# A change to a kernel

A Trainium2 kernel in raw Bass. Each change is traced through the code before it is run; then its result is given, and at the end why.

## The inputs

From the reference program:

~~~python
D_MODEL = 2048
BATCH = 1
SEQ = 128
DEPTH = 1
DEC_BATCH = 1
DEC_SEQ = 512
PAST_LEN = 128
GRID_W = 64
DN_HEADS = 8
DN_DK = 128
DN_DV = 128
DN_CONV = 5
ML_HEADS = 4
ML_DK = 128
ML_DV = 256
CHUNK = 64
N_EXPERTS = 16
EC_CAPACITY = 2
D_EXPERT = 1024
N_MOD = 6
EPS = 1e-6
DN_QK = DN_HEADS * DN_DK
DN_V = DN_HEADS * DN_DV
ML_QK = ML_HEADS * ML_DK
ML_V = ML_HEADS * ML_DV
DN_CONV_CH = 2 * DN_QK + DN_V
IN_SIZES = (DN_QK, DN_QK, DN_V, DN_V, 2 * DN_HEADS, 2 * DN_HEADS,
            ML_QK, ML_QK, ML_V, ML_V, 2 * ML_HEADS, 2 * ML_HEADS,
            D_MODEL, D_MODEL)
D_IN = sum(IN_SIZES)
kernel_name = 'hybrid_deltanet_mlstm_ec_diffusion_step'
_drawn_inputs = setup_inputs
def setup_inputs(seed: int = 0) -> dict:
    key = jax.random.key(seed)
    ks = iter(jax.random.split(key, 40))
    f32 = jnp.float32
    D = D_MODEL
    def nrm(shape, scale):
        return jax.random.normal(next(ks), shape, f32) * scale
    def gain(shape):
        return 1.0 + nrm(shape, 0.02)
    dt = jnp.exp(jax.random.uniform(next(ks), (DEPTH, 2, DN_HEADS), f32, -6.9, -2.3))
    a_init = jax.random.uniform(next(ks), (DEPTH, 2, DN_HEADS), f32, 1.0, 16.0)
    f_bias = jax.random.uniform(next(ks), (DEPTH, 2, ML_HEADS), f32, 3.0, 6.0)
    return {
        'x_prompt': nrm((BATCH, SEQ, D), 1.0),
        'x_sample': nrm((DEC_BATCH, DEC_SEQ, D), 1.0),
        'state_dn': nrm((DEC_BATCH, DEPTH, 2, DN_HEADS, DN_DK, DN_DV), 0.1),
        'state_ml_c': nrm((DEC_BATCH, DEPTH, 2, ML_HEADS, ML_DK, ML_DV), 0.1),
        'state_ml_n': nrm((DEC_BATCH, DEPTH, 2, ML_HEADS, ML_DK), 0.1),
        'state_ml_m': nrm((DEC_BATCH, DEPTH, 2, ML_HEADS), 0.5),
        'c': nrm((DEC_BATCH, D), 1.0),
        'c_ctx': nrm((D,), 1.0),
        'w_mod': nrm((DEPTH, D, N_MOD * D), 0.5 * D ** -0.5),
        'b_mod': nrm((DEPTH, N_MOD * D), 0.02),
        'pre1_gain': gain((DEPTH, D)),
        'w_in': nrm((DEPTH, D, D_IN), D ** -0.5),
        'b_in': nrm((DEPTH, D_IN), 0.02),
        'dn_conv_w': nrm((DEPTH, DN_CONV, DN_CONV_CH), DN_CONV ** -0.5),
        'dn_a_log': jnp.log(a_init),
        'dn_dt_bias': dt + jnp.log(-jnp.expm1(-dt)),
        'dn_onorm': gain((DEPTH, DN_DV)),
        'ml_i_bias': nrm((DEPTH, 2, ML_HEADS), 0.1),
        'ml_f_bias': f_bias,
        'ml_onorm': gain((DEPTH, ML_HEADS, ML_DV)),
        'w_up_a': nrm((DEPTH, DN_V, D), DN_V ** -0.5),
        'w_up_b': nrm((DEPTH, ML_V, D), ML_V ** -0.5),
        'w_out': nrm((DEPTH, D, D), D ** -0.5),
        'post1_gain': gain((DEPTH, D)),
        'pre2_gain': gain((DEPTH, D)),
        'w_router': nrm((DEPTH, D, N_EXPERTS), D ** -0.5),
        'w_gate': nrm((DEPTH, N_EXPERTS, D, D_EXPERT), D ** -0.5),
        'w_up': nrm((DEPTH, N_EXPERTS, D, D_EXPERT), D ** -0.5),
        'w_down': nrm((DEPTH, N_EXPERTS, D_EXPERT, D), D_EXPERT ** -0.5),
        'post2_gain': gain((DEPTH, D)),
    }
def setup_inputs(seed=0):
    import zlib
    import numpy as np
    out = dict(_drawn_inputs(seed))
    spreads = {}
    factors = {'state_ml_c': 2.963,
     'state_ml_n': 4.22,
     'state_ml_m': 2.889,
     'ml_onorm': 4.866,
     'post1_gain': 3.479,
     'post2_gain': 8.0}
    for name, (base, spread) in spreads.items():
        noise = np.random.default_rng([zlib.crc32(name.encode()), seed]).standard_normal(out[name].shape)
        drawn = base * np.exp(spread * noise) if base else spread * noise
        out[name] = jnp.asarray(drawn.astype(out[name].dtype))
    for name, factor in factors.items():
        out[name] = (out[name] * factor).astype(out[name].dtype)
    return out
~~~

## The kernel

This version passes the check below. Parts that the changes do not touch are left out, as marked.

~~~python
from contextlib import ExitStack
import numpy as np
import concourse.bass as bass
from concourse import mybir
ALU = mybir.AluOpType
ACT = mybir.ActivationFunctionType
F32 = mybir.dt.float32
F32R = mybir.dt.float32r
BF16 = mybir.dt.bfloat16
U32 = mybir.dt.uint32
AX = mybir.AxisListType
P = 128
# ... lines 13 to 17 left out
GRID_W = 64
# ... lines 19 to 55 left out
class Bank:
    def __init__(self, tensor, filled, emptied, names):
        self.t, self.filled, self.emptied = tensor, filled, emptied
        self.before = {name: n for n, name in enumerate(names)}
    def wait_free(self, eng, step, fill):
        wait(eng, self.emptied, self.before[step, fill])
    def wait_filled(self, eng, step, fill):
        wait(eng, self.filled, self.before[step, fill] + 1)
    def wait_emptied(self, eng, step, fill):
        wait(eng, self.emptied, self.before[step, fill] + 1)
# ... lines 66 to 69 left out
        self.sem = sem
# ... lines 71 to 79 left out
def h4(ap):
    return ap.rearrange("p (h n) -> p h n", h=4)
# ... lines 82 to 85 left out
def rows_of_columns(pe, k, bank, columns4, d):
    for h in range(4):
        pe.matmul(bank[:, h * P:(h + 1) * P], columns4[:, h:h + 1].to_broadcast([P, P]), k.ident, start=(h == 0),
                  stop=False, is_transpose=True, skip_group_check=True)
    return pe.matmul(h4(bank[:]), k.ident_bf[:], all_heads(k.neg_bf[:, d, :]), start=False, stop=True,
# ... lines 91 to 95 left out
MOD_GROUPS = 6
# ... lines 97 to 127 left out
def phase_front(nc, k):
# ... lines 129 to 132 left out
    with ExitStack() as mem:
# ... lines 134 to 179 left out
        CUT = CHUNKS[0][1] - NP_TOK
# ... lines 181 to 203 left out
        bank = [[k.bank[2 * b], k.bank[2 * b + 1]] for b in range(2)]
# ... lines 205 to 218 left out
        with nc.Block() as block:
# ... lines 220 to 265 left out
            def _(pool):
# ... lines 267 to 272 left out
                for n in range(N_TILES - 2):
# ... lines 274 to 276 left out
                    elif n < T_MLQ:
                        pool.wait_ge(s["silu"], n + 2)
                    elif n < PAIR_TILE:
                        pool.wait_ge(s["evac"], n + 4)
                    elif n % 2 == 0:
# ... lines 282 to 293 left out
            def _(pe):
# ... lines 295 to 311 left out
                def turn_mod(g):
# ... lines 313 to 315 left out
                    for u in range(4):
                        mm = pe.transpose(mod_turn(g)[:, u * P:(u + 1) * P], rows[:, u * P:(u + 1) * P], k.ident)
                    mm.then_inc(s["mod_turned"], 1)
                def turn_x(kk):
                    if kk >= 2:
                        pe.wait_ge(s["h_affine"], kk - 1)
                    for t in range(TT):
                        out = x_prompt[kk % 2][:, 0:P] if t == 0 else x_sample[kk % 2][:, (t - 1) * P:t * P]
                        mm = pe.transpose(out, x_tok[:, t, kk * P:(kk + 1) * P], k.ident)
# ... lines 325 to 393 left out
                for o in range(QK_TILES + 1, N_CLASSIC):
# ... lines 395 to 397 left out
                    if o == T_MLQ + 1:
                        pe.wait_ge(s["gates_read"], 1)
                        pe.wait_ge(s["mod_stored"], 2)
                        for t in range(TT):
                            mm = pe.transpose(k.bank[6][:, t * 48:(t + 1) * 48], gm[:, t * P:(t + 1) * P],
                                              k.ident[0:48, 0:48])
                        mm.then_inc(s["gates_turned"], 1)
                for p in range(N_PAIRS):
# ... lines 406 to 427 left out
                    if p == VECTOR_PAIR + 1:
                        pe.wait_ge(s["vec_ready"], 1)
                        pe.transpose(k.bank[4][:, 0:P], k.vec[:].rearrange("p v c k -> p (v c k)"), k.ident
# ... lines 431 to 444 left out
            def _(act):
# ... lines 446 to 460 left out
                def copy_mod(g):
                    act.wait_ge(s["mod_used"], KT * (g + 1))
                    wait(act, s["mod_turned"], g)
                    for j in range(4):
                        cp = act.activation(rows[32 * j:32 * j + 2, :], mod_sum(g)[32 * j:32 * j + 2, :], ACT.Copy)
# ... lines 466 to 475 left out
                def high(o):
                    place = FRONT_PLACE["win", o]
                    wait_landed(act, place)
                    act.activation(w_hi[1 - o % 2][:].rearrange("p k n -> p (k n)"), ring[place % FRONT_SLOTS][:],
                                   ACT.Copy).then_inc(s["win_high"], 1)
# ... lines 481 to 526 left out
                def to_columns(out, banks, b, r0=0, r1=P):
                    out = out[r0:r1, NP_TOK:T].rearrange("p (c r) -> p r c", r=ROWS)
                    cut = CUT // GRID_W
                    for dst, src in ((out[:, 0:cut, :], banks[0][r0:r1, P:P + CUT]),
                                     (out[:, cut:ROWS, :], banks[1][r0:r1, 0:NS_TOK - CUT])):
# ... lines 532 to 543 left out
                def s_high(i, out, src):
                    act.wait_ge(s["s_sum"], i + 1)
                    act.activation(out, src, ACT.Copy).then_inc(s["s_high"], 1)
                def part_high(p, j):
# ... lines 548 to 554 left out
                    act.activation(part_hi[m % HI_SLOTS][:], part(p, j)[:], ACT.Copy).then_inc(s["part_high"], 1)
# ... lines 556 to 571 left out
                for p in range(N_PAIRS):
# ... lines 573 to 575 left out
                    act.activation(u2[:], bank_a[:, 0:HALF_T], ACT.Copy)
# ... lines 577 to 599 left out
            def _(dve):
# ... lines 601 to 696 left out
                def t_sum(p, j):
# ... lines 698 to 702 left out
                    elif j == T3:
                        dve.wait_ge(s["b22_in"], 16 * (p + 1))
                        combine(out, part(p, B22)[:], b12[:], ALU.subtract).then_inc(s["t_sum"], 1)
                    elif j == T2:
# ... lines 707 to 750 left out
                for p in range(N_PAIRS):
                    na, nb = PAIR_TILE + 2 * p, PAIR_TILE + 2 * p + 1
                    turned = na < T_MLQ + PERM_TILES
                    cut = CUT // GRID_W
# ... lines 755 to 767 left out
                    c21, c22 = ((columns_of(ob[b][:], cut, ROWS) if turned else ob[b][:, HALF_T:T]) for b in range(2))
# ... lines 769 to 793 left out
                    if turned:
                        dve.tensor_tensor(ob[0][:, 0:P], ob[0][:, 0:P], bank_a[:, 0:P], ALU.add)
                        c11 = columns_of(ob[0][:], 0, cut)
# ... lines 797 to 810 left out
                    if turned:
                        add_out(ob[1][:, 0:P], bank_d[:, 0:P], bias(nb), u2[:, 0:P])
                        made = add_out(columns_of(ob[1][:], 0, cut), grid(bank_d[:, P:HALF_T]), bias(nb),
# ... lines 814 to 824 left out
A_FILLS = [["kT", "G", "KK", *first] + [f"{x}{s}" for s in LEVELS[1:]] + ["XTend", "KS", "P", "O"]
           for x, first in (("Y", ["XY1"]), ("XT", []))]
FIRST_STEP, LAST_STEP = 0, TT - 1
FRESH = ("kT", "vT", "KK", "QK")
KEEP_V1, KEEP_KK1, KEEP_QK1, KEEP_V2, KEEP_QK2 = range(5)
def dn_left_out(q):
    return {FIRST_STEP: ("QS", "KS", *(FRESH if q % 2 else ())), 3: FRESH, LAST_STEP: (*FRESH, "S")}
B_FILLS = [["vT", "QK"] + [f"XY{s}" for s in LEVELS[1:]] + ["QS", "S"], ["vT", "QK", "QS", "S"]]
EARLY_HEADS = (3, 4)
def a_names(q):
    names = in_steps(A_FILLS[q % 2], dn_left_out(q))
    for step in EARLY_HEADS:
# ... lines 837 to 839 left out
def columns(ap, s, other, heads=P):
    if s == P // 2:
        return bass.AP(ap.tensor, ap.offset + (s if other else 0), [list(ap.ap[0]), [heads, 4], [1, s]])
    pair = [s, 2] if other else [3 * s, 2]
    return bass.AP(ap.tensor, ap.offset + (s if other else 0),
                   [list(ap.ap[0]), [heads, 4], [4 * s, P // (4 * s)], pair, [1, s]])
def phase_deltanet(nc, k):
    with ExitStack() as mem:
# ... lines 848 to 850 left out
            return [sb(f"{name}{q}", [P, 4, P]) for q in range(4)]
        staged = [sb(f"dn_staged{d}", [P, 24, P]) for d in range(2)]
        ktok, vtok, DT, sc = (quads(n) for n in ("ktok", "vtok", "decayT", "scoresT"))
        XT, KK, vn, vs = (quads(n) for n in ("XT", "keys_keys", "vnew", "vweighted"))
        NT = [sb(f"LT{p}", [P, 2, 4, P]) for p in range(2)]
        E, O = ([[sb(f"X_{n}{p}_{b}", [P, 4, P]) for b in range(2)] for p in range(2)] for n in ("even", "odd"))
        Y = [sb(f"Y{p}", [P, 4, P]) for p in range(2)]
        strip = [[sb(f"LT_level{s}_{p}", [P, 4, P]) for s in LEVELS] for p in range(2)]
        S = [[sb(f"S{'ps'[x]}{q}", [P, 4, P]) for q in range(4)] for x in range(2)]
        A = [Bank(k.bank[q], k.sem(f"dnA_filled{q}"), k.sem(f"dnA_emptied{q}"), a_names(q)) for q in range(4)]
        B = [Bank(k.bank[4 + q], k.sem(f"dnB_filled{q}"), k.sem(f"dnB_emptied{q}"), in_steps(B_FILLS[q % 2], dn_left_out(q))) for q in range(4)]
        landed = [k.sem(f"dn_landed{d}") for d in range(2)]
        v_landed = [k.sem(f"dn_v_landed{d}") for d in range(2)]
        used = [k.sem(f"dn_stage_used{d}") for d in range(2)]
        zeroed, state_in, prompt_done, state_out = (k.sem(n) for n in ("dn_zeroed", "dn_state_in", "dn_prompt_done",
                                                                       "dn_state_out"))
        QUADS = [(q, q % 2, 4 * (q // 2)) for q in range(4)]
        x24, e24, l24, gg = (mem.enter_context(nc.sbuf_tensor(n, [P, TT, 24], F32)) for n in (
            "gate_x", "gate_e", "gate_l", "gate_gg"))
# ... lines 870 to 875 stand in the diff
        spilled, v_back, kk_back, qk_back = (k.sem("dn_" + n) for n in ("spilled", "v_back", "kk_back", "qk_back"))
        SPILLED = {1: 16 * 12, 2: 16 * 20}
        def keys_of(step, q):
            return (q - q % 2, q, q, q ^ 1, q)[step]
        def tile_at(step, d):
            return step if d == 0 or step == 0 else TT - step
        def values_of(step, q):
            return q - q % 2 if step == FIRST_STEP else q
        def cut(eng, p, n):
            s = LEVELS[n]
            both = NT[p][:]
            lower_upper = bass.AP(both.tensor, both.offset, [list(both.ap[0]), [P, 4], [2 * s, P // (2 * s)],
                                                             [4 * P + s, 2], [1, s]])
            cells = dict(b=P // (2 * s), two=2)
            mask = k.level(n).rearrange("p (b two s) -> p b two s", **cells).unsqueeze(1)
            return eng.tensor_tensor(strip[p][n][:].rearrange("p h (b two s) -> p h b two s", **cells), lower_upper,
                                     mask.to_broadcast([P, 4, P // (2 * s), 2, s]), ALU.mult)
        def steps(eng, body):
            for step in range(TT):
                body(step, (step, (TT - step) % TT), min(step, 1))
        with nc.Block() as block:
            @block.sync
            def _(sp):
# ... lines 899 to 928 left out
                for q in range(4):
                    A[q].wait_emptied(sp, 1, "KK")
                    keep(KEEP_KK1, q, KK)
# ... lines 932 to 946 left out
                for q in range(4):
                    A[q].wait_filled(sp, 2, "O")
                    bring(KEEP_QK2, q, vn, qk_back)
                for p in range(2):
                    sp.wait_ge(LT_made[p], 4)
                for q in range(4):
                    bring(KEEP_KK1, q, KK, kk_back)
# ... lines 954 to 956 left out
                    bring(KEEP_V1, q, vtok, v_back)
                for q in range(4):
                    A[q].wait_filled(sp, 3, "O")
                    bring(KEEP_QK1, q, vn, qk_back)
                sp.wait_ge(k.rows_out, 16)
                sp.wait_ge(k.last_stored, 32)
                sp.wait_ge(prompt_done, 4)
                for q, d, h0 in QUADS:
                    sp.dma_start(k.o_sdn[d, h0:h0 + 4].rearrange("h p n -> p h n"), S[0][q][:]
                                 ).then_inc(state_out, 16)
                sp.wait_ge(state_out, 64)
            @block.gpsimd
            def _(pool):
                pool.memset(k.o_dn[:], 0.0)
                for q in range(4):
                    pool.memset(S[0][q][:], 0.0)
                pool.drain().then_inc(zeroed, 1)
                def strips_of(step, tiles, _):
# ... lines 975 to 981 stand in the diff
            def _(pe):
                def fill(bank, step, name, args, width=P):
                    bank.wait_free(pe, step, name)
                    for h in range(4):
                        terms = args(h)
                        for n, (lhs, rhs) in enumerate(terms):
                            mm = pe.matmul(bank.t[:, h * width:(h + 1) * width], lhs, rhs, start=(n == 0),
                                           stop=(n == len(terms) - 1))
                    mm.then_inc(bank.filled, 1)
                def turn(bank, step, name, src):
                    bank.wait_free(pe, step, name)
                    for h in range(4):
                        mm = pe.transpose(bank.t[:, h * P:(h + 1) * P], src(h), k.ident)
                    mm.then_inc(bank.filled, 1)
                def wait_rows(step, d, arrived):
                    pe.wait_ge(arrived[0 if step == FIRST_STEP else d], 16 if step == FIRST_STEP else 16 * (step + 1 - d))
                def queries_state(step, q, d, h0, x):
                    fill(B[q], step, "QS", lambda h: [(staged[d][:, h0 + h, :], S[x][q][:, h, :])])
# ... lines 1000 to 1004 left out
                def body(step, tiles, x):
                    read = (staged[0], staged[0]) if step == FIRST_STEP else staged
# ... lines 1007 to 1012 left out
                        turn(B[q], step, "vT", lambda h: read[d][:, 16 + h0 + h, :])
                    if step == FIRST_STEP:
                        pe.wait_ge(bf, 3)
                    if step not in EARLY_HEADS:
                        decay_rows(step)
                    for q, d, h0 in fresh:
                        fill(A[q], step, "KK", lambda h: [(kh(h), kh(h))])
                    for q, d, h0 in fresh:
                        fill(B[q], step, "QK", lambda h: [(kh(h), read[d][:, h0 + h, :])])
                    for p in range(2):
                        pe.wait_ge(first_strip[p], step + 1)
                        turn(A[2 * p], step, "XY1", lambda h: strip[p][0][:, h, :])
                    if not fresh:
                        for q, d, h0 in QUADS[1::2]:
                            wait_rows(step, d, landed)
                            queries_state(step, q, d, h0, x)
                    for n, s in enumerate(LEVELS[1:], 1):
                        c = (n + 1) % 2
                        for p in range(2):
# ... lines 1032 to 1037 stand in the diff
                            turn(A[2 * p + 1], step, f"XT{s}", lambda h: O[p][c][:, h, :])
                        for p in range(2):
                            A[2 * p].wait_emptied(pe, step, f"Y{s}")
                            A[2 * p + 1].wait_emptied(pe, step, f"XT{s}")
                            fill(B[2 * p], step, f"XY{s}", lambda h: [(XT[2 * p][:, h, :], Y[p][:, h, :])])
                    for q, d, h0 in QUADS:
                        p = q // 2
                        pe.wait_ge(even_ready[p], step * 7 + 7) if d == 0 else B[2 * p].wait_emptied(pe, step, "XY64")
                        pe.wait_ge(carried[p], step * 6 + 6)
                        turn(A[q], step, "XTend", lambda h: (E, O)[d][p][0][:, h, :])
                    if step + 1 in EARLY_HEADS:
                        decay_rows(step + 1)
                    pe.wait_ge(zeroed, 1) if x == 0 else pe.wait_ge(state_in, 64)
                    if step > FIRST_STEP:
                        for q, d, h0 in QUADS:
                            if fresh or d == 0:
                                queries_state(step, q, d, h0, x)
                            fill(A[q], step, "KS", lambda h: [(staged[d][:, 8 + h0 + h, :], S[x][q][:, h, :])])
                    for q, d, h0 in QUADS:
                        if step > FIRST_STEP:
# ... lines 1058 to 1064 left out
                    for q, d, h0 in QUADS:
                        fill(A[q], step, "O", lambda h: [(sc[q][:, h, :], vn[q][:, h, :])])
                        if step < LAST_STEP:
                            keys = ktok[keys_of(step, q)]
                            fill(B[q], step, "S", lambda h: [(keys[:, h, :], vs[q][:, h, :])])
# ... lines 1070 to 1076 left out
            def _(act):
# ... lines 1078 to 1085 left out
                act.activation(k.eG[:], k.G[:], ACT.Exp)
                act.activation(k.wS[:], k.wS[:], ACT.Exp)
                act.activation(k.eT[:], k.g_tot[:], ACT.Exp)
                act.drain().then_inc(ba, 1)
                def decays(step):
                    for q, d, h0 in QUADS:
                        A[q].wait_filled(act, step, "G")
                        for h in range(4):
                            c = d * 8 + h0 + h
                            ex = act.activation(DT[q][:, h, :], A[q].t[:, h * P:(h + 1) * P], ACT.Exp,
                                                bias=col(k.nG[:], tile_at(step, d), c, c + 1))
                        ex.then_inc(A[q].emptied, 1)
                def body(step, tiles, x):
                    fresh = {0: QUADS[0::2], 1: QUADS, 2: QUADS}.get(step, ())
                    for q, d, h0 in fresh:
                        A[q].wait_filled(act, step, "kT")
                        act.activation(ktok[q][:], h4(A[q].t[:]), ACT.Copy).then_inc(A[q].emptied, 1)
                        B[q].wait_filled(act, step, "vT")
                        act.activation(vtok[q][:], h4(B[q].t[:]), ACT.Copy).then_inc(B[q].emptied, 1)
# ... lines 1105 to 1111 stand in the diff
                        act.activation(vn[q][:], h4(B[q].t[:]), ACT.Copy).then_inc(B[q].emptied, 1)
                    for n, s in enumerate(LEVELS[1:], 1):
                        for p in range(2):
                            A[2 * p].wait_filled(act, step, f"Y{s}")
                            act.activation(Y[p][:], h4(A[2 * p].t[:]), ACT.Copy).then_inc(A[2 * p].emptied, 1)
                            A[2 * p + 1].wait_filled(act, step, f"XT{s}")
                            act.activation(XT[2 * p][:], h4(A[2 * p + 1].t[:]), ACT.Copy
                                           ).then_inc(A[2 * p + 1].emptied, 1)
                            b = n % 2
                            act.activation(columns(E[p][b][:], s, True), columns(O[p][1 - b][:], s, True), ACT.Copy)
                            act.activation(columns(O[p][b][:], s, False), columns(O[p][1 - b][:], s, False), ACT.Copy
                                           ).then_inc(carried[p], 1)
                    for q, d, h0 in QUADS:
                        A[q].wait_filled(act, step, "XTend")
                        act.activation(XT[q][:], h4(A[q].t[:]), ACT.Copy).then_inc(A[q].emptied, 1)
                    if step + 1 in EARLY_HEADS:
                        decays(step + 1)
                    if step in SPILLED:
                        act.wait_ge(spilled, SPILLED[step])
                    for q, d, h0 in QUADS:
                        A[q].wait_filled(act, step, "P")
                        for h in range(4):
                            c = d * 8 + h0 + h
                            ex = act.activation(vn[q][:, h, :], A[q].t[:, h * P:(h + 1) * P], ACT.Copy,
                                                scale=col(k.beta[:], tiles[d], c, c + 1))
                            if step < LAST_STEP:
# ... lines 1138 to 1143 stand in the diff
                dve.tensor_tensor(x24[:, :, 0:16], k.gates[:, :, 16:32], all_heads(k.rowp[:, R_DT:R_DT + 16], TT),
                                  ALU.add)
                dve.scalar_tensor_tensor(out=x24[:, :, 16:24], in0=k.gates[:, :, 40:48], scalar=-1.0,
                                         in1=all_heads(k.rowp[:, R_FB:R_FB + 8], TT), op0=ALU.mult, op1=ALU.subtract)
                dve.drain()
                dve.scalar_tensor_tensor(out=e24[:], in0=x24[:], scalar=-1.0, in1=x24[:], op0=ALU.mult, op1=ALU.min
                                         ).then_inc(bf, 1)
                dve.tensor_copy(k.ident_bf[:], k.ident)
                for d in range(2):
                    dve.tensor_copy(k.neg_bf[:, d, :], k.neg[d])
                dve.tensor_tensor(k.ci[:], k.gates[:, :, 32:40], all_heads(k.rowp[:, R_IB:R_IB + 8], TT), ALU.add)
                dve.wait_ge(ba, 1)
                dve.scalar_tensor_tensor(out=gg[:], in0=x24[:], scalar=0.0, in1=l24[:], op0=ALU.max, op1=ALU.add)
                dve.drain()
                dve.scalar_tensor_tensor(out=gg[:, :, 0:16], in0=gg[:, :, 0:16], scalar=-1.0,
                                         in1=all_heads(al[:], TT), op0=ALU.mult, op1=ALU.mult)
                dve.tensor_scalar(gg[:, :, 16:24], gg[:, :, 16:24], -1.0, None, ALU.mult)
                dve.drain().then_inc(bf, 1)
                dve.wait_ge(bp, 1)
# ... lines 1163 to 1166 left out
                dve.tensor_copy(k.g_tot[:], cum[2][:, :, 0:16])
                dve.tensor_copy(k.b_tot[:], cum[2][:, :, 16:24])
                dve.drain()
                dve.tensor_scalar(k.nG[:], k.G[:], -1.0, None, ALU.mult)
                dve.tensor_tensor(k.wS[:], k.g_tot[:], k.G[:], ALU.subtract)
                dve.tensor_tensor(k.ci[:], k.ci[:], k.b_ml[:], ALU.subtract)
                dve.drain().then_inc(bf, 1)
                dve.wait_ge(ba, 2)
                dve.tensor_scalar(k.neg_eG[:], k.eG[:], -1.0, None, ALU.mult)
                dve.tensor_tensor(k.bw[:], k.beta[:], k.wS[:], ALU.mult)
                dve.drain()
                dve.wait_ge(zeroed, 1)
                def carry(p, n):
                    s, b = LEVELS[n], n % 2
                    old, heads = (k.ident, 0) if n == 0 else (O[p][1 - b][:], P)
                    dve.tensor_copy(columns(E[p][b][:], s, True), columns(old, s, True, heads))
                    dve.tensor_copy(columns(O[p][b][:], s, False), columns(old, s, False, heads))
                def triangles(step, p):
                    for q, d, h0 in QUADS[2 * p:2 * p + 2]:
# ... lines 1186 to 1195 stand in the diff
                        for h in range(4):
                            c = d * 8 + h0 + h
                            op = dve.scalar_tensor_tensor(
                                out=NT[p][:, 1 - d, h, :], in0=keys[:, h, :],
                                scalar=col(k.beta[:], tile_at(step, d), c, c + 1), in1=DT[q][:, h, :],
                                op0=ALU.mult, op1=ALU.mult)
# ... lines 1202 to 1208 stand in the diff
                    bank.wait_filled(dve, step, f"XY{s}")
                    old, heads = (k.ident, 0) if n == 0 else (E[p][1 - b][:], P)
                    product = bank.t[:]
                    if n > 0:
                        dve.wait_ge(carried[p], step * 6 + n)
                    dve.tensor_tensor(columns(E[p][b][:], s, False), columns(old, s, False, heads),
                                      columns(product, s, False), ALU.subtract).then_inc(even_ready[p], 1)
                    dve.tensor_tensor(columns(O[p][b][:], s, True), columns(old, s, True, heads),
                                      columns(product, s, True), ALU.subtract).then_inc(bank.emptied, 1)
                def body(step, tiles, x):
# ... lines 1219 to 1236 stand in the diff
                                op = dve.tensor_tensor(sc[q][:], h4(B[q - d].t[:]), DT[q][:], ALU.mult)
                                if d == 1:
                                    op.then_inc(B[q - 1].emptied, 1)
                        if step > FIRST_STEP and n == 2:
                            for q, d, h0 in QUADS:
                                if step < 3:
                                    B[q].wait_emptied(dve, step, "QK")
                                else:
                                    dve.wait_ge(qk_back, 64 * (step - 2))
                                dve.tensor_tensor(sc[q][:], vn[q][:], DT[q][:], ALU.mult)
                    if step > FIRST_STEP:
                        for q, d, h0 in QUADS:
                            B[q].wait_filled(dve, step, "QS")
                            for h in range(4):
                                c = d * 8 + h0 + h
                                o = col(k.o_dn[:], tiles[d], (h0 + h) * P, (h0 + h + 1) * P)
                                op = dve.scalar_tensor_tensor(out=o, in0=B[q].t[:, h * P:(h + 1) * P],
                                                              scalar=col(k.eG[:], tiles[d], c, c + 1), in1=o,
                                                              op0=ALU.mult, op1=ALU.add)
                            op.then_inc(B[q].emptied, 1)
                            A[q].wait_filled(dve, step, "KS")
                            if step < 3:
                                dve.wait_ge(spilled, SPILLED[step])
                            else:
                                dve.wait_ge(v_back, 64 * (step - 2))
                            for h in range(4):
                                c = d * 8 + h0 + h
                                op = dve.scalar_tensor_tensor(out=vtok[q][:, h, :], in0=A[q].t[:, h * P:(h + 1) * P],
                                                              scalar=col(k.neg_eG[:], tiles[d], c, c + 1),
                                                              in1=vtok[q][:, h, :], op0=ALU.mult, op1=ALU.add)
                            op.then_inc(A[q].emptied, 1)
                    dve.drain()
# ... lines 1269 to 1274 stand in the diff
                            dve.drain()
                        o = col(k.o_dn[:], tiles[d], h0 * P, (h0 + 4) * P)
                        dve.tensor_tensor(o, o, A[q].t[:], ALU.add).then_inc(A[q].emptied, 1)
                        if step < LAST_STEP:
                            B[q].wait_filled(dve, step, "S")
                            for h in range(4):
                                c = d * 8 + h0 + h
                                op = dve.scalar_tensor_tensor(out=S[x][q][:, h, :], in0=S[x][q][:, h, :],
                                                              scalar=col(k.eT[:], tiles[d], c, c + 1),
                                                              in1=B[q].t[:, h * P:(h + 1) * P], op0=ALU.mult,
                                                              op1=ALU.add)
                            op.then_inc(B[q].emptied, 1)
                    dve.drain()
                    if x == 0:
                        dve.sem_inc(prompt_done, 4)
                steps(dve, body)
M_FILLS = {"A": ["kT", "QK", "NP1", "NP3"], "B": ["v01", "NQ0", "NQ2", "S0", "S2"],
           "C": ["v23", "NQ1", "NQ3", "S1", "S3"], "D": ["Cbc", "Mbc", "NP0", "NP2"]}
ML_LEFT_OUT = {FIRST_STEP: [f"NQ{h}" for h in range(4)], LAST_STEP: ["kT"] + [f"S{h}" for h in range(4)]}
def phase_mlstm(nc, k):
    DA = DV_ML + 1
    with ExitStack() as mem:
# ... lines 1297 to 1304 left out
        S = [dirs(f"C{'ps'[x]}", [P, 4, DA]) for x in range(2)]
# ... lines 1306 to 1309 left out
        bank = [{f: Bank(k.bank[4 * d + n], k.sem(f"ml{f}_filled{d}"), k.sem(f"ml{f}_emptied{d}"), in_steps(M_FILLS[f], ML_LEFT_OUT))
                 for n, f in enumerate("ABCD")} for d in range(2)]
# ... lines 1312 to 1327 left out
        with nc.Block() as block:
# ... lines 1329 to 1366 left out
            def _(pe):
                def body(step, tiles, x, buf, loads):
                    staged = staged2[buf] if step > FIRST_STEP else (k.ml_first, k.ml_first)
# ... lines 1370 to 1385 left out
                    for d in range(2):
                        b = bank[d]
                        if step == FIRST_STEP:
# ... lines 1389 to 1391 left out
                        if step < LAST_STEP:
                            b["A"].wait_free(pe, step, "kT")
                            for h in range(4):
                                mm = pe.transpose(b["A"].t[:, h * P:(h + 1) * P], staged[d][:, 4 + h, :], k.ident)
                            mm.then_inc(b["A"].filled, 1)
                        for n, f in enumerate("BC"):
                            b[f].wait_free(pe, step, ("v01", "v23")[n])
                            for j in range(4):
                                mm = pe.transpose(b[f].t[:, j * P:(j + 1) * P], staged[d][:, 8 + 4 * n + j, :], k.ident)
# ... lines 1401 to 1411 left out
                    if step > FIRST_STEP:
# ... lines 1413 to 1422 left out
                    for h in range(4):
                        for d in range(2):
                            within(d, h)
                            if h < 2 and step > FIRST_STEP:
# ... lines 1427 to 1437 left out
            def _(act):
                def output(step, d, h):
# ... lines 1440 to 1442 left out
                    op = act.activation(o, nu[step % 2][d][:, h, 0:DV_ML], ACT.Copy,
# ... lines 1444 to 1446 left out
                def body(step, tiles, x, buf, loads):
                    for d in range(2):
                        b = bank[d]
                        if step < LAST_STEP:
                            b["A"].wait_filled(act, step, "kT")
                            wait(act, s[d]["kw"], step)
                            act.activation(ktok[d][:], h4(b["A"].t[:]), ACT.Copy).then_inc(b["A"].emptied, 1)
                        for n, f in enumerate("BC"):
                            b[f].wait_filled(act, step, ("v01", "v23")[n])
                            act.activation(vtok[d][:, 2 * n:2 * n + 2, 0:DV_ML],
                                           b[f].t[:].rearrange("p (h n) -> p h n", h=2), ACT.Copy
                                           ).then_inc(b[f].emptied, 1)
                    for d in range(2):
                        b = bank[d]
                        b["D"].wait_filled(act, step, "Mbc")
                        act.activation(nMl[d][:].unsqueeze(2), h4(b["D"].t[:])[:, :, END[d]:END[d] + 1], ACT.Copy)
# ... lines 1463 to 1465 left out
                        act.drain().then_inc(b["D"].emptied, 1)
                    for d in range(2):
                        act.wait_ge(s[d]["enm"], step + 1)
                        if step > FIRST_STEP:
# ... lines 1470 to 1472 left out
                    for h in range(4):
                        for d in range(2):
                            if step > FIRST_STEP:
                                fq = "BC"[h % 2]
                                bank[d][fq].wait_filled(act, step, f"NQ{h}")
                                act.activation(nu[step % 2][d][:, h, :], bank[d][fq].t[:, 0:DA], ACT.Copy,
                                               scale=inter[d][:, h:h + 1]).then_inc(bank[d][fq].emptied, 1)
# ... lines 1480 to 1493 left out
            def _(dve):
# ... lines 1495 to 1523 left out
                def body(step, tiles, x):
                    for d in range(2):
                        b = bank[d]
                        b["D"].wait_filled(dve, step, "Cbc")
                        dve.tensor_reduce(mx[d][:], h4(b["D"].t[:]), AX.X, ALU.max).then_inc(b["D"].emptied, 1)
# ... lines 1529 to 1539 left out
                    for d in range(2):
# ... lines 1541 to 1543 left out
                        dve.scalar_tensor_tensor(out=PT[d][:], in0=h4(b["A"].t[:]), scalar=K_SCALE, in1=ET[d][:],
                                                 op0=ALU.mult, op1=ALU.mult).then_inc(b["A"].emptied, 1)
# ... lines 1546 to 1550 left out
                    for h in range(4):
                        for d in range(2):
# ... lines 1553 to 1555 left out
                            if step == FIRST_STEP:
                                dve.tensor_copy(this[:, h, :], b[fp].t[:, 0:DA]).then_inc(b[fp].emptied, 1)
                            else:
                                b[fq].wait_emptied(dve, step, f"NQ{h}")
                                dve.tensor_tensor(this[:, h, :], this[:, h, :], b[fp].t[:, 0:DA], ALU.add
                                                  ).then_inc(b[fp].emptied, 1)
# ... lines 1562 to 1572 left out
                    for h in range(4 if step < LAST_STEP else 0):
                        for d in range(2):
                            f = bank[d]["BC"[h % 2]]
                            f.wait_filled(dve, step, f"S{h}")
                            dve.scalar_tensor_tensor(out=S[x][d][:, h, :], in0=S[x][d][:, h, :],
                                                     scalar=carry[d][:, h:h + 1], in1=f.t[:, 0:DA],
                                                     op0=ALU.mult, op1=ALU.add).then_inc(f.emptied, 1)
# ... lines 1580 to 1591 left out
def phase_branch_outputs(nc, k):
    with ExitStack() as mem:
# ... lines 1594 to 1605 left out
        with nc.Block() as block:
# ... lines 1607 to 1619 left out
            def _(act):
# ... lines 1621 to 1626 left out
                for n in range(2):
                    act.wait_ge(k.merge_landed[n], 16)
                    act.activation(k.merge_hi[n][:], k.merge_ring[:, n], ACT.Copy).then_inc(first_high, 1)
                act.wait_ge(ml_rs_made, 1)
                for t in range(TT):
                    for h in range(H_ML):
                        v = k.o_ml[:, t, h * DV_ML:(h + 1) * DV_ML]
                        op = act.activation(v, v, ACT.Copy, scale=ml_rs[:, t, h:h + 1])
                    op.then_inc(ml_scaled, 1)
            @block.vector
            def _(dve):
# ... lines 1638 to 1640 left out
                def gate(b, t):
                    y, g = ((k.yaT, k.z_gate), (k.ybT, k.mo_gate))[b]
                    for half in range(2):
                        dve.wait_ge(turned, 2 * TT * b + 2 * t + half + 1)
                        src, cs = h4(bank(b, t, half)[:]), slice(4 * half, 4 * half + 4)
# ... lines 1646 to 1669 left out
            def _(pe):
                for b, (o, scaled) in enumerate(((k.o_dn, dn_scaled), (k.o_ml, ml_scaled))):
                    for t in range(TT):
                        pe.wait_ge(scaled, t + 1)
                        for half in range(2):
# ... lines 1675 to 1677 left out
                            for j in range(4):
                                c = 4 * half + j
                                mm = pe.transpose(bank(b, t, half)[:, j * P:(j + 1) * P], o[:, t, c * P:(c + 1) * P],
                                                  k.ident)
# ... lines 1682 to 1689 left out
def phase_merge(nc, k):
    def overlay(stack, specs):
        return [stack.enter_context(nc.sbuf_tensor(n, shape, dt)) for n, shape, dt in specs]
    with ExitStack() as mem:
# ... lines 1694 to 1744 left out
        with nc.Block() as block:
# ... lines 1746 to 1789 left out
            def _(pe):
# ... lines 1791 to 1830 left out
                def turn_h(t):
                    for b in range(4):
# ... lines 1833 to 1835 left out
                        for j in range(4):
                            kk = 4 * b + j
                            mm = pe.transpose(k.bank[4 + b][:, j * P:(j + 1) * P], y2[:, t, kk * P:(kk + 1) * P], k.ident)
# ... lines 1839 to 1847 left out
                def turn_logits(group):
                    pe.wait_ge(s["logits_copied"], group + 1)
                    for t in GROUPS[group]:
                        mm = pe.transpose(back_bank(group)[:, t * N_EXP:(t + 1) * N_EXP], logT[:, t * P:(t + 1) * P],
                                          k.ident[0:N_EXP, 0:N_EXP])
                    mm.then_inc(s["logits_back"], 1)
                def turn_affinities(group):
                    pe.wait_ge(s["aff"], group + 1)
                    for t in GROUPS[group]:
                        out = k.bank[2][0:N_EXP, 0:P] if t == 0 else k.bank[3][0:N_EXP, (t - 1) * P:t * P]
                        mm = pe.transpose(out, aff[:, t, :], k.ident)
# ... lines 1859 to 1880 left out
                pe.transpose(k.bank[0][0:CAP, 0:N_EXP], val[:], k.ident[0:N_EXP, 0:N_EXP])
                pe.transpose(k.bank[0][0:CAP, N_EXP:2 * N_EXP], indf[:], k.ident[0:N_EXP, 0:N_EXP]
                             ).then_inc(s["choice_turned"], 1)
            @block.scalar
            def _(act):
                def high(n):
# ... lines 1887 to 1889 left out
                    act.activation(w_hi[n % 2][:], slot(n), ACT.Copy).then_inc(s["w_high"], 1)
                def split(kk, part):
                    lo, hi = PARTS[part]
                    return act.activation(y_hi[part][:, kk, :], y[:, kk, lo:hi], ACT.Copy)
                def evict(c, t):
# ... lines 1895 to 1903 left out
                    act.activation(y2[:, t, 512 * c:512 * (c + 1)], fill_bank(f)[:], ACT.Copy)
# ... lines 1905 to 1915 left out
                def copy_turned(t):
                    for b in range(4):
# ... lines 1918 to 1920 left out
                        act.activation(hT[t % 2][:, 4 * b:4 * b + 4, :], h4(k.bank[4 + b][:]), ACT.Copy
                                       ).then_inc(s["copied"], 1)
                def copy_logits(group):
                    a, b = GROUPS[group][0], GROUPS[group][-1] + 1
                    act.wait_ge(s["logits"], b)
                    act.activation(logT[:, a * P:b * P], k.bank[group][0:N_EXP, 0:(b - a) * P], ACT.Copy
                                   ).then_inc(s["logits_copied"], 1)
                def high_expert(n):
                    act.wait_ge(k.expert_landed[n], 16)
                    act.activation(first_hi[n][:], h4(k.expert_ring[:, n]), ACT.Copy).then_inc(k.we_high, 1)
# ... lines 1931 to 2142 left out
def phase_experts(nc, k):
# ... lines 2144 to 2147 left out
    with ExitStack() as mem:
# ... lines 2149 to 2180 left out
        with nc.Block() as block:
# ... lines 2182 to 2219 left out
            def _(pe):
                def turn_x(i, b, r):
# ... lines 2222 to 2226 left out
                    for j in range(4):
                        kk = 4 * r + j
                        mm = pe.transpose(x_bank(0 if first else 1, r)[:, j * P:j * P + CAP], xe[b % 2][:, kk * P:(kk + 1) * P],
                                          k.ident[0:CAP, 0:CAP])
                    mm.then_inc(s["xe_turned"], 1)
                def turn_hidden(i, b, c):
                    pe.wait_ge(s["hidden"], i * 4 + (2 * b + c + 3))
                    pe.wait_ge(s["h_lowed"], i * 4 + (2 * b + c + 1))
                    for f in range(4):
                        mm = pe.transpose(h_bank[:, f * P:f * P + CAP], hr[:, f * P:(f + 1) * P],
                                          k.ident[0:CAP, 0:CAP])
# ... lines 2238 to 2287 left out
            def _(act):
                def high(n):
# ... lines 2290 to 2292 left out
                    act.activation(w_hi[n % NSPLIT][:], w[:, n % NSLOT].rearrange("p (k n) -> p k n", n=HALF), ACT.Copy
                                   ).then_inc(s["we_high"], 1)
                def x_high(e, r):
                    act.wait_ge(s["xe_turned"], 4 * e + r + 1)
                    act.activation(x_hi[:, 4 * r:4 * r + 4, :], h4(x_bank(e, r)[:])[:, :, 0:CAP], ACT.Copy
# ... lines 2298 to 2302 left out
                def hidden_high(e, c):
                    act.wait_ge(s["h_turned"], 2 * e + c + 2)
                    act.activation(h_hi[:, 4 * c:4 * c + 4, :], h4(h_bank[:])[:, :, 0:CAP], ACT.Copy
                                   ).then_inc(s["h_high"], 1)
                def gated(e, c):
# ... lines 2308 to 2310 left out
                    act.activation(ye[e % 2][:, c * 512:(c + 1) * 512], down_bank[c][0:CAP, :], ACT.Copy,
# ... lines 2312 to 2341 left out
            def _(dve):
# ... lines 2343 to 2350 left out
                def x_low(e, r):
                    dve.wait_ge(s["x_high"], 4 * e + r + 1)
                    dve.tensor_tensor(x_lo[:, 4 * r:4 * r + 4, :], h4(x_bank(e, r)[:])[:, :, 0:CAP],
# ... lines 2354 to 2359 left out
                def hidden_low(e, c):
                    dve.wait_ge(s["h_high"], 2 * e + c + 1)
                    dve.tensor_tensor(h_lo[:, 4 * c:4 * c + 4, :], h4(h_bank[:])[:, :, 0:CAP],
# ... lines 2363 to 2402 left out
def build(nc, ins, outs):
    with ExitStack() as ctx:
# ... lines 2405 to 2417 left out
        k.bank = [ctx.enter_context(nc.psum_tensor(f"bank{b}", [P, 512], F32)) for b in range(8)]
# ... lines 2419 to 2426 left out
        k.ident = k.const[:, C_ID:C_ID + P]
# ... lines 2428 to 2433 left out
        with ExitStack() as front:
            k.gates = sb(front, "gates", [P, TT, 48])
            with ExitStack() as split:
                _, k.h_lo_sum = (split.enter_context(nc.sbuf_tensor(n, [P, 2, KT, T // 2], F32, side="right"))
# ... lines 2438 to 2489 left out
def mod_tiles(w):
    halves = w.reshape(KT, P, MOD_GROUPS, 2, 1024)[:, :, 0:2].transpose(3, 0, 1, 2, 4)
    whole = w.reshape(KT, P, MOD_GROUPS, D)[:, :, 2:].transpose(2, 0, 1, 3)
    return np.concatenate([halves.reshape(-1, P, D), whole.reshape(-1, P, D)])
# ... lines 2494 to 2548 left out
~~~

## The check

Each version is built for the chip and then run in the instruction-level simulator with its race detector on. The run must end, and the outputs must be finite and agree with the reference within bounds. A version can fail by a data race, a semaphore race, a deadlock, NaN or inf, wrong values, a read of memory that it has not written, or a refusal by the build. The simulator fills memory that was never written with NaN and refuses most reads of bytes that still belong to an earlier tile.

## Change 1, to the kernel above

~~~diff
--- before.py
+++ after.py
@@ -870,6 +870,7 @@
         al = sb("gate_al", [P, 16])
         bf, ba, bp = (k.sem(n) for n in ("gates_by_vector", "gates_by_scalar", "gates_by_tensor"))
         gate_bank = k.bank[7]
+        base_ready = [k.sem(f"dn_base_ready{p}") for p in range(2)]
         first_strip, strips, even_ready, carried, LT_made = (
             [k.sem(f"dn_{n}{p}") for p in range(2)] for n in ("first_strip", "strips", "even_ready", "carried",
                                                               "LT_made"))
@@ -975,7 +976,7 @@
                     for n in range(1, len(LEVELS)):
                         for p in range(2):
                             if n == 1:
-                                pool.wait_ge(LT_made[p], step + 1)
+                                pool.wait_ge(first_strip[p], step + 1)
                             cut(pool, p, n).then_inc(strips[p], 1)
                 steps(pool, strips_of)
             @block.tensor
@@ -1032,6 +1033,8 @@
                             pe.wait_ge(even_ready[p], step * 7 + n)
                             if n > 1:
                                 pe.wait_ge(carried[p], step * 6 + (n - 1))
+                            elif step in EARLY_HEADS:
+                                pe.wait_ge(base_ready[p], step - 2)
                             pe.wait_ge(strips[p], step * 6 + n)
                             fill(A[2 * p], step, f"Y{s}", lambda h: [(strip[p][n][:, h, :], E[p][c][:, h, :])])
                             (A if n == 1 else B)[2 * p].wait_emptied(pe, step, f"XY{s // 2}")
@@ -1105,7 +1108,7 @@
                     if step not in EARLY_HEADS:
                         decays(step)
                     for q in range(4 if step in (1, 2) else 0):
-                        A[q].wait_filled(act, step, "KK")
+                        act.wait_ge(LT_made[q // 2], step + 1)
                         act.activation(KK[q][:], h4(A[q].t[:]), ACT.Copy).then_inc(A[q].emptied, 1)
                     for q in range(4 if step in (1, 2) else 0):
                         B[q].wait_filled(act, step, "QK")
@@ -1138,6 +1141,10 @@
                                 ex = act.activation(vs[q][:, h, :], A[q].t[:, h * P:(h + 1) * P], ACT.Copy,
                                                     scale=col(k.bw[:], tiles[d], c, c + 1))
                         ex.then_inc(A[q].emptied, 1)
+                    for p in range(2 if step + 1 in EARLY_HEADS else 0):
+                        act.activation(columns(E[p][0][:], 1, True), columns(k.ident, 1, True, 0), ACT.Copy)
+                        act.activation(columns(O[p][0][:], 1, False), columns(k.ident, 1, False, 0), ACT.Copy
+                                       ).then_inc(base_ready[p], 1)
                 steps(act, body)
             @block.vector
             def _(dve):
@@ -1186,10 +1193,11 @@
                         if step == FIRST_STEP:
                             A[q - d].wait_filled(dve, step, "KK")
                             keys = h4(A[q - d].t[:])
+                        elif step < 3:
+                            A[q].wait_filled(dve, step, "KK")
+                            keys = h4(A[q].t[:])
                         else:
-                            if step < 3:
-                                A[q].wait_emptied(dve, step, "KK")
-                            elif step == 4:
+                            if step == 4:
                                 dve.wait_ge(kk_back, 64)
                             keys = KK[keys_of(step, q)][:]
                         A[q].wait_emptied(dve, step, "G")
@@ -1202,7 +1210,6 @@
                     if step == FIRST_STEP:
                         op.then_inc(A[2 * p].emptied, 1)
                     dve.drain().then_inc(LT_made[p], 1)
-                    cut(dve, p, 0).then_inc(first_strip[p], 1)
                 def halves(step, n, p):
                     s, b = LEVELS[n], n % 2
                     bank = (A if n == 0 else B)[2 * p]
@@ -1219,18 +1226,16 @@
                     if x == 1:
                         dve.wait_ge(state_in, 64)
                     for q, d, h0 in QUADS:
-                        if d == 0:
+                        if d == 0 and step not in EARLY_HEADS:
                             A[q].wait_filled(dve, step, "G")
                             carry(q // 2, 0)
                     for p in range(2):
                         if step not in EARLY_HEADS:
                             triangles(step, p)
-                        if step == FIRST_STEP:
-                            halves(step, 0, p)
+                            cut(dve, p, 0).then_inc(first_strip[p], 1)
                     for n in range(len(LEVELS)):
                         for p in range(2):
-                            if step > FIRST_STEP or n > 0:
-                                halves(step, n, p)
+                            halves(step, n, p)
                         if step == FIRST_STEP and n == 0:
                             for q, d, h0 in QUADS:
                                 B[q - d].wait_filled(dve, step, "QK")
@@ -1269,6 +1274,8 @@
                     if step + 1 in EARLY_HEADS:
                         for p in range(2):
                             triangles(step + 1, p)
+                        for p in range(2):
+                            cut(dve, p, 0).then_inc(first_strip[p], 1)
                     for q, d, h0 in QUADS:
                         A[q].wait_filled(dve, step, "O")
                         if x == 0 and d == 1:
~~~

### Trace

1. The hunks in order:
   - Two new semaphores, `base_ready[p]`.
   - The GpSimd queue's n == 1 wait moves from `LT_made[p]` to `first_strip[p]`.
   - PE gains a `base_ready[p]` wait at n == 1 of steps 3 and 4.
   - ACT's KK copy at steps 1 and 2 waits for `LT_made[q // 2]` instead of the KK fill.
   - ACT writes level-1 base columns into `E[p][0]` and `O[p][0]` at the end of steps 2 and 3.
   - DVE reads keys from PSUM bank A[q] at steps 1 and 2.
   - `cut(dve, p, 0)` leaves `triangles`.
   - DVE's `carry` is limited to steps 0 to 2, the body cuts after each `triangles`, and step 0's first `halves` joins the loop.
   - At the end of steps 2 and 3, both `triangles` run and then both cuts.

2. `base_ready`: increments come only from ACT, at the ends of steps 2 and 3, so each p reads 1 and then 2. PE waits for `step - 2`, which is 1 at step 3 and 2 at step 4. The `elif` belongs to `if n > 1`, so it fires at n == 1. Counts agree. The total of semaphores across phases cannot be formed from the printed lines; growth is two.

3. `first_strip`: the body cut is indented under `if step not in EARLY_HEADS`, giving values 1, 2, 3 in steps 0, 1, 2. The tail cuts of steps 2 and 3 give 4 and 5. PE and GpSimd both wait for `step + 1`, so 1 to 5. Does GpSimd now read `NT[p]` too early? The cut follows `dve.drain().then_inc(LT_made[p], 1)`, so its increment comes after the drained NT writes. The wait is stronger than before.

4. Could NT be overwritten while GpSimd still cuts? At the tail of step 2, DVE has finished `halves` 6. Its XY64 product needed Y64, and PE waited `strips[p]` at `step*6 + n` for every level, 18 by then. The cuts of step 2 are complete. Strip 0 is likewise safe: DVE waited for XY1 filled, the PE read of it. The pool's later strips are rewritten only after `first_strip` of the next step, past those same PE reads.

5. KK in PSUM at step 1: PE fills KK in A[q] for all four q, since `fresh` is all quads. DVE waits filled KK, then emptied G, and reads `h4(A[q].t[:])` with one PSUM tensor input, DT in SBUF, as at step 0 in form. Can ACT read the same bank at the same time? ACT waits `LT_made[q // 2]` at 2 (step 1) or 3 (step 2), incremented by the drain after both quads of the pair. The accesses are serial. PE's next fill (XY1 in even banks, XT2 in odd) needs the KK emptied increment, which only ACT gives at these steps. No bank collision.

6. Does that dependency close a cycle? Step 1: ACT has already copied kT and vT and run `decays(1)` before it waits. DVE needs G emptied, the KK fill and `state_in`. PE needs kT and G emptied for KK, vT emptied for QK. Then DVE makes LT 0, cut 0, LT 1, cut 1; ACT copies KK 0 to 3, then QK; PE turns XY1. The chain moves forward. One new edge is `state_in`: DVE waits 64 before `triangles`, while sync waits for KK emptied before its `keep`. The place where sync issues the state loads is among left-out lines, and nothing printed puts it after that wait.

7. Step 2: ACT stops at `LT_made` 3 before copying QK. DVE must finish step 1, including `spilled >= 192`, whose twelve stores depend on step-1 copies already issued by ACT. PE finishes O and S of step 1 before its step-2 fills. The QK copy of step 2 is not needed by any step-1 work. No loop appears.

8. SBUF KK at step 3: `triangles(3)` reads `KK[q ^ 1]`, written by ACT at step 2, and DVE's wait for KK emptied is gone. Is the read ordered? Before this tail DVE waited for KS filled on every A[q] in step 2; each KS fill passed `wait_free`, whose count includes KK emptied at step 2. That orders all four copies before the reads. The overwrite of KK at step 2 against the step-1 store: ACT waited `SPILLED[1]`. Sync's `LT_made[p] >= 4` still means `triangles(3)` is finished, and step 4 still waits `kk_back` 64.

9. Base columns, write side. At the end of step 2, `E[p][0]` and `O[p][0]` hold level 64, n = 6, b = 0. Their last readers are the XTend turns. ACT has waited XTend filled for all q, and those turns waited `even_ready` 7 of the step or XY64 emptied, plus `carried`. Earlier DVE writes and reads of these tiles are therefore finished. The write is safe against them.

10. Base columns against `halves(3, 0)`, which may run while ACT writes. With s = 1, `other` covers 4k+1 and 4k+2; not-other covers 4k and 4k+3. ACT writes E other and O not-other; DVE writes E not-other and O other. DVE reads only `k.ident` and the XY1 product there. Bytes are disjoint, and together they fill each tile.

11. Base columns, read side at steps 3 and 4. PE's Y2 fill and XT2 turn read E and O at c = 0 after `base_ready` and `even_ready`; XT2 also follows XY1 emptied. ACT's own n = 1 carry reads `O[p][0]`, a same-engine read after write; it waits Y2 filled, which PE gave after `base_ready`, and XT2 filled covers DVE's part. DVE `halves(3, 1)` waits `carried` at 19, later on the ACT queue, which the Trainium skill calls strict FIFO; XY2 filled also descends from the PE wait.

12. Operands: the ACT access patterns are partition plus four free dimensions, the same rank as its existing s = 2 carry; `k.ident` with head step 0 is a source broadcast. ACT Copy of 0 and 1 keeps the values DVE copied.

13. Step 0 ordering: `halves(0, 0, 0)` now follows `triangles(0, 1)`. PE can turn XY1 for p = 0 early, then waits `first_strip[1]`; DVE reaches that without needing either product. The loop calls each `halves` once, so `even_ready` stays seven per step.

14. No fault follows from the printed lines. The riskiest new access is ACT writing `E[p][0]` and `O[p][0]` ahead of steps 3 and 4; `A[q].wait_filled(act, step, "XTend")` closes the write side and `pe.wait_ge(base_ready[p], step - 2)` the read side. The remaining doubt is the unprinted place of the state loads. The forecast is a pass.

Verdict before the run: it passes the check (chance of passing: 89 in 100).

### Result

The version passed the check.

## Why change 1 passed

A near version failed with a data race:

~~~text
PsumBankConflict: PSUM bank conflict (core 0): DVE READ(bank0) and the earlier Activation READ(bank0) both use PSUM bank 0, partitions 0-31, and nothing orders them: the earlier instruction is Activation instruction #699 and engine DVE is only synchronized with Activation instructions through #686.
Prior Instruction I-14439 : ACT Activation wait:S[dnA_filled0]>=16 out=[dt.float32@keys_keys0_set:[[512, 128], [1, 512]]] in=[dt.float32@bank0_set:[[512, 128], [1, 512]], 0, 1, 0] func=ActivationFunctionType.Copy 
[cut]
~~~

From that version to this one:

~~~diff
--- before.py
+++ after.py
@@ -1109,9 +1109,6 @@
                         decays(step)
                     for q in range(4 if step in (1, 2) else 0):
-                        A[q].wait_filled(act, step, "KK")
-                        act.activation(KK[q][:], h4(A[q].t[:]), ACT.Copy)
-                    for q in range(4 if step in (1, 2) else 0):
                         act.wait_ge(LT_made[q // 2], step + 1)
-                        act.drain().then_inc(A[q].emptied, 1)
+                        act.activation(KK[q][:], h4(A[q].t[:]), ACT.Copy).then_inc(A[q].emptied, 1)
                     for q in range(4 if step in (1, 2) else 0):
                         B[q].wait_filled(act, step, "QK")
~~~

The change makes DVE read the KK product straight from PSUM at steps 1 and 2 (`keys = h4(A[q].t[:])`), while ACT must copy the same bank into `KK[q]`. Two engines on one bank and quadrant is where it could most easily break. The line that keeps it right is `act.wait_ge(LT_made[q // 2], step + 1)` placed before the copy: `LT_made` rises on the DVE drain after both quads of the pair are read, so ACT's read comes strictly after DVE's. The copy then carries `A[q].emptied`, which holds back PE's next fill of the bank.

The near version copied as soon as `A[q].wait_filled(act, step, "KK")` passed, and put the `LT_made` wait only before the drain that raised `emptied`. Both engines were then released by the same fill. The message names this: a DVE READ of bank0 and an Activation READ of bank0, its output `keys_keys0_set`, DVE synchronized with Activation only through #686 while the copy is #699. The rule that two reads by different engines also conflict is in the message and on the Trainium skill's PSUM page, which reports wrong data and `PSUM_COLLISION` on trn2 for ScalarE and VectorE reads of one bank × quadrant.

The trace in hindsight. The forecast was right, and step 5 decided it: it put ACT's copy after the `LT_made` drain, the exact order whose loss the near version shows. Step 10 holds where it says "DVE reads only `k.ident` and the XY1 product there": at n = 0 `halves` takes `old` from `k.ident` and `product` from the bank, and its writes to `E[p][0]` and `O[p][0]` are the ones the step lists just before. Steps 6 and 14 rested on left-out lines for where the state loads are issued; the result settles that doubt and the semaphore total of step 2. Step 7's twelve stores rest on `SPILLED[1]` = 192 and partly left-out sync lines.

To carry over. When a change lets a second engine read a PSUM bank directly, check that the two engines' reads themselves are ordered by a semaphore, not only that the release of the bank waits for both.
